# A change to a kernel

A Trainium2 kernel in Tile for eight cores. Each change is traced through the code before it is run; then its result is given, and at the end why.

## The inputs

From the reference program:

~~~python
D_MODEL = 2048
BATCH = 1
SEQ = 256
DEPTH = 1
HEAD_DIM = 128
A_HEADS = 8
DIL_PATTERNS = ((128, 1), (512, 4), (2048, 16))
B_Q_HEADS = 8
B_KV_HEADS = 2
GRID_W = 64
ROPE_THETA = 10000.0
Q_BLOCK = 128
NORM_EPS = 1e-6
PEER_HEADS = 8
PEER_N_KEYS = 128
PEER_N_EXPERTS = PEER_N_KEYS * PEER_N_KEYS
PEER_QUERY_DIM = 256
PEER_TOPK = 16
TOKEN_BLOCK = 128
A_WIDTH = A_HEADS * HEAD_DIM
B_Q_WIDTH = B_Q_HEADS * HEAD_DIM
B_KV_WIDTH = B_KV_HEADS * HEAD_DIM
MIX_WIDTH = A_WIDTH + B_Q_WIDTH
IN_COLS = 3 * A_WIDTH + B_Q_WIDTH + 2 * B_KV_WIDTH
kernel_name = "hybrid_dilated_gqa_peer_encoder"
_drawn_inputs = setup_float32
def setup_float32(seed: int = 0) -> dict:
    key = jax.random.key(0)
    ks = jax.random.split(key, 12)
    f32 = jnp.float32
    x = jax.random.normal(ks[0], (BATCH, SEQ, D_MODEL), f32)
    norm1_g = 1.0 + 0.02 * jax.random.normal(ks[1], (DEPTH, D_MODEL), f32)
    w_in = jax.random.normal(ks[2], (DEPTH, D_MODEL, IN_COLS), f32) * D_MODEL ** -0.5
    q_norm_g = 1.0 + 0.02 * jax.random.normal(ks[3], (DEPTH, HEAD_DIM), f32)
    k_norm_g = 1.0 + 0.02 * jax.random.normal(ks[4], (DEPTH, HEAD_DIM), f32)
    w_out = jax.random.normal(ks[5], (DEPTH, MIX_WIDTH, D_MODEL), f32) * MIX_WIDTH ** -0.5
    norm2_g = 1.0 + 0.02 * jax.random.normal(ks[6], (DEPTH, D_MODEL), f32)
    peer_w_query = jax.random.normal(ks[7], (DEPTH, D_MODEL, PEER_HEADS * PEER_QUERY_DIM), f32) * D_MODEL ** -0.5
    peer_sub_keys = jax.random.normal(ks[8], (DEPTH, PEER_HEADS, 2, PEER_N_KEYS, PEER_QUERY_DIM // 2), f32) * (PEER_QUERY_DIM // 2) ** -0.5
    peer_u = jax.random.normal(ks[9], (DEPTH, PEER_N_EXPERTS, D_MODEL), f32) * D_MODEL ** -0.5
    peer_v = jax.random.normal(ks[10], (DEPTH, PEER_N_EXPERTS, D_MODEL), f32) * PEER_HEADS ** -0.5
    final_norm_g = 1.0 + 0.02 * jax.random.normal(ks[11], (D_MODEL,), f32)
    return {"x": x, "norm1_g": norm1_g, "w_in": w_in, "q_norm_g": q_norm_g,
            "k_norm_g": k_norm_g, "w_out": w_out, "norm2_g": norm2_g,
            "peer_w_query": peer_w_query, "peer_sub_keys": peer_sub_keys,
            "peer_u": peer_u, "peer_v": peer_v, "final_norm_g": final_norm_g}
def setup_float32(seed=0):
    import zlib
    import numpy as np
    out = dict(_drawn_inputs(seed))
    spreads = {}
    factors = {'norm1_g': 3.409,
     'q_norm_g': 7.441,
     'k_norm_g': 8.0,
     'final_norm_g': 8.462,
     'norm2_g': 7.006}
    for name, (base, spread) in spreads.items():
        noise = np.random.default_rng([zlib.crc32(name.encode()), seed]).standard_normal(out[name].shape)
        drawn = base * np.exp(spread * noise) if base else spread * noise
        out[name] = __import__('jax').numpy.asarray(drawn.astype(out[name].dtype))
    for name, factor in factors.items():
        out[name] = (out[name] * factor).astype(out[name].dtype)
    return out
def setup_inputs():
    return {k: jnp.asarray(v).astype(jnp.bfloat16) for k, v in setup_float32(0).items()}
~~~

## The kernel

This version passes the check below. Parts that the changes do not touch are left out, as marked.

~~~python
import math
import ml_dtypes
import numpy as np
import concourse.bass as bass
from concourse import mybir
BF = mybir.dt.bfloat16
F32 = mybir.dt.float32
I32 = mybir.dt.int32
U32 = mybir.dt.uint32
FR = mybir.dt.float32r
A = mybir.AluOpType
AF = mybir.ActivationFunctionType
AX = mybir.AxisListType
G = [list(range(8))]
KB = 1024
EPS = 1e-6
SC = 128 ** -0.5
def input_shard_spec():
    return {
        "peer_u": (None, ("core_a", "core_b", "hbm"), None),
        "peer_v": (None, ("core_a", "core_b", "hbm"), None),
    }
def _consts():
    i = np.arange(128)
    ident = np.eye(128)
    iota = np.tile(i[None, :], (128, 1))
    mask = (i[:, None] // 8 == i[None, :] // 8).astype(np.float32)
    sel = [(i[None, :] == 2 * i[:, None] + j - 128 * h).astype(np.float32) for h in range(2) for j in range(2)]
    cb = np.concatenate([ident, iota, mask] + sel, axis=1).astype(ml_dtypes.bfloat16)
# ... lines 30 to 40 left out
    bias = np.stack([lm - 2.0 ** -(h + 1.0) * d for h in range(8)])
    bias = bias.reshape(8, 2, 128, 256).transpose(0, 2, 1, 3).reshape(8, 128, 512)
    bhi = bias.astype(ml_dtypes.bfloat16)
    bias = np.concatenate([bhi, (bias - bhi.astype(np.float64)).astype(ml_dtypes.bfloat16)], axis=2)
    codes = []
# ... lines 46 to 48 left out
    codes = np.tile(np.array(codes, dtype=np.int32)[None, :], (128, 1))
    return cb, rope, np.ascontiguousarray(bias), np.ascontiguousarray(codes)
SEG = ((0, 1, 16), (1, 2, 8), (2, 4, 5), (4, 8, 3), (8, 16, 1))
MAN = {mybir.EngineType.PE, mybir.EngineType.DVE, mybir.EngineType.Activation}
NC = sum((b - a) * n for a, b, n in SEG)
def exchange(tc, out, in_, stream=None, **kw):
    with tc.collective(replica_groups=G, shared_outs=[out], sems=1, stream=stream) as cc:
        (r,) = cc.sems
        n = cc.remote_dma_broadcast_einops(out, in_, remote_sem=r, **kw)
        cc.wait_inc(r, n, acquire=[out])
def kernel(tc, ins, outs):
# ... lines 60 to 67 left out
    with tc.sbuf_pool(name="big", bufs=1) as big, tc.sbuf_pool(name="sm", bufs=1) as sm, tc.psum_pool(name="ps", bufs=8) as pp:
        def ps(shape=(128, 512), dt=F32):
            return pp.tile(list(shape), dt, name="ps", tag="ps")
        def at(kb, shape, dt, name):
            return big.tile(list(shape), dt, name=name, offset=int(kb * KB))
        def st(shape, dt, name):
            return sm.tile(list(shape), dt, name=name)
        UT = [at(4 * i, [128, 8, 128, 2], BF, f"ut{i}") for i in range(16)]
# ... lines 76 to 92 left out
        bias = at(26, [128, 2, 2, 256], BF, "bias")
# ... lines 94 to 96 left out
        x1t = [at(168 + 4 * t, [128, 8, 2, 128], BF, f"x1t{t}") for t in range(2)]
        cb = st([128, 7, 128], BF, "cb")
        g1n = st([16, 128], BF, "g1n")
        g2c = st([128, 2], BF, "g2c")
        def dep(x, y, sync=True):
            c = mybir.DependencyClass.Sync if sync else mybir.DependencyClass.NoSync
            tc.add_manual_dep(x.ins, y.ins.name, mybir.DependencyInfo(c, mybir.DependencyReason.DATA), reason="order")
# ... lines 104 to 113 left out
        def load_w(w, c0):
            for h in range(4):
                nc.sync.dma_start(out=w[:, 4 * h:4 * h + 4], in_=wi[:, 4 * h:4 * h + 4, bass.ds(pid * 128 + c0, 128)])
# ... lines 117 to 123 left out
        load_w(wva, 2048)
        nc.sync.dma_start(out=bias[:], in_=bias_d[bass.ds(pid, 1)].rearrange("a p (h b c) -> (a p) h b c", h=2, b=2))
        for t in range(2):
            nc.sync.dma_start(out=xs[:, t], in_=ins["x"][0, 128 * t:128 * t + 128, bass.ds(pid * 256, 256)])
# ... lines 128 to 133 left out
        for q in range(8):
            nc.sync.dma_start(out=wq[:, q], in_=wqv[:, q, :, :, bass.ds(pid * 256, 256)])
        nc.sync.dma_start(out=cb[:, 1:7], in_=cbv[:, 1:7])
        def load_u(i, gate=None):
            u = at(64 + 4 * i, [128, 4, 512], BF, f"u{i}")
            ul = ins["peer_u"][0, 128 * i:128 * i + 128].rearrange("(c el) (a f) -> el a c f", el=32, a=4)
            for a in range(4):
                d = nc.sync.dma_start(out=u[32 * a:32 * a + 32], in_=ul[:, a])
                if gate is not None:
                    dep(d, gate)
            return u
        def trans_u(i, u):
            uu = u[:].rearrange("p c f -> p (c f)").bitcast(U32).rearrange("p (c b q i) -> p q c b i", c=4, b=2, q=8)
            nc.vector.transpose(out=UT[i][:].rearrange("p q e j -> p (q e j)").bitcast(U32).rearrange("p (q c e) -> p q c e", q=8, c=4), in_=uu)
        us = [load_u(i) for i in range(1)]
        idb = cb[:, 0]
        idf = st([128, 128], F32, "idf")
        ones = st([128, 128], F32, "ones")
# ... lines 152 to 160 left out
        wzs = st([128, 128], BF, "wzs")
        nc.gpsimd.memset(wzs[:], 0.0)
        def warm(n, src=None):
            p = ps()
            for _ in range(n):
                if src is None:
                    nc.tensor.matmul(p[:], lhsT=wz[:, 0:128], rhs=wz[:], start=True, stop=True)
                else:
                    nc.tensor.matmul(p[:, 0:256], lhsT=wzs[:], rhs=src, start=True, stop=True)
        def rstd_of(ms, name, w=2, eps=True):
            if eps:
                m = st([ms.shape[0], w], F32, name + "m")
                nc.gpsimd.tensor_scalar(out=m[:], in0=ms, scalar1=EPS, scalar2=None, op0=A.add)
                ms = m[:]
            r = st([ms.shape[0], w], F32, name)
            nc.gpsimd.tensor_tensor(out=r[:], in0=ms, in1=nhalf[0:ms.shape[0], 0:w], op=A.pow)
            return r
        def diag(col, name):
            dg = at(24, [128, 2, 128], F32, name + "d") if name == "r1b" else st([128, 2, 128], F32, name + "d")
            for t in range(2):
                nc.vector.tensor_scalar(out=dg[:, t], in0=idf[:], scalar1=col[:, t:t + 1], scalar2=None, op0=A.mult)
            return dg
        def rowcast(col, name, dg):
            p = ps()
            nc.tensor.matmul(p[:, 0:256], lhsT=ones[:], rhs=dg[:].rearrange("p t n -> p (t n)"), start=True, stop=True)
            r = at(42, [128, 256], F32, name) if name == "r1b" else st([128, 256], F32, name)
            nc.scalar.copy(out=r[:], in_=p[:, 0:256])
            return r
# ... lines 189 to 195 left out
        def pt_hi(p, w, n, k):
            for t in range(2):
                nc.tensor.matmul(p[t], lhsT=xhi[:, k, 128 * t:128 * t + 128], rhs=w[:, k], start=k == 0 and t == 0, stop=False, skip_group_check=True)
        def pt_lo(p, w, n, k):
            for t in range(2):
                nc.tensor.matmul(p[t], lhsT=xlo[:, k, 128 * t:128 * t + 128], rhs=w[:, k], start=False, stop=k == 15, skip_group_check=True)
# ... lines 202 to 240 left out
        def hd_pass(p, w, x, first, last):
            for k in range(16):
                nc.tensor.matmul(p[:, 0:256], lhsT=w[:, k], rhs=x[:, k], start=first and k == 0, stop=last and k == 15)
# ... lines 244 to 259 left out
        def rope_tr(i, ropd):
            p = ps()
            for t in range(2):
                nc.tensor.transpose(p[:, 128 * t:128 * t + 128], ropd[:, t], idf[:])
            qt = at(22 + i, [128, 256], FR, f"bT{i}")
            nc.scalar.copy(out=qt[:], in_=p[:, 0:256])
            qkT[i] = qt
        mixr = []
        mo_src = []
        def scores(s, qT, kT, bz):
            for t in range(2):
                if bz:
                    for h in range(2):
                        nc.tensor.matmul(s[t][:, 0:256], lhsT=idb, rhs=bias[:, h, t], start=h == 0, stop=False)
            for t in range(2):
                yield nc.tensor.matmul(s[t][:, 0:256], lhsT=qT[:, 128 * t:128 * t + 128], rhs=kT[:], start=not bz, stop=True)
        def softmax_a(s):
            mx = st([128, 2], F32, "mxB")
            pe = at(20, [128, 2, 256], BF, "peB")
            sm_ = st([128, 2], F32, "smB")
            for t in range(2):
                sv = s[t][:, 0:256]
                nc.vector.tensor_reduce(out=mx[:, t:t + 1], in_=sv, axis=AX.X, op=A.max, negate=True)
            for t in range(2):
                nc.scalar.activation(out=pe[:, t], in_=s[t][:, 0:256], func=AF.Exp, bias=mx[:, t:t + 1], scale=1.0, accum_out=sm_[:, t:t + 1])
            return pe, sm_
        def softmax_b(a, pe, sm_):
            rc = st([128, 2], F32, "rc" + "AB"[a])
            for t in range(2):
                nc.vector.reciprocal(out=rc[:, t:t + 1], in_=sm_[:, t:t + 1])
                nc.vector.tensor_scalar(out=pe[:, t], in0=pe[:, t], scalar1=rc[:, t:t + 1], scalar2=None, op0=A.mult)
        def tr_p(a, pe):
            p = ps((128, 2, 256), BF)
            for t in range(2):
                for kt in range(2):
                    nc.tensor.transpose(p[:, kt, 128 * t:128 * t + 128], pe[:, t, 128 * kt:128 * kt + 128], idb)
            pT = at(59, [128, 2, 256], BF, "pTA") if a == 0 else at(21, [128, 2, 256], BF, "pTB")
            nc.vector.tensor_copy(out=pT[:], in_=p[:])
            return pT
        def attend(a, pT, v):
            name = "AB"[a]
            o = ps()
            for kt in range(2):
                nc.tensor.matmul(o[:, 0:256], lhsT=v[:, kt], rhs=pT[:, kt], start=kt == 0, stop=kt == 1)
            mo = st([128, 256], BF, "mo" + name)
            g = nc.scalar.copy(out=mo[:], in_=o[:, 0:256])
            mo_src.append(mo[:])
            mr = at(128 + 4 * a, [128, 8, 256], BF, "mr" + name)
            exchange(tc, mr[:], mo[:], stream="m" + name, repeat="R p t -> S p R t")
            mixr.append((a, mr))
            return g
# ... lines 311 to 315 left out
        with tc.manual_schedule(engines=MAN):
# ... lines 317 to 343 left out
            sA = [ps(), ps()]
            scA = scores(sA, qaT, kaT, True)
            for k in range(8, 16):
                nc.tensor.matmul(pqa[:, 0:256], lhsT=wqa[:, k], rhs=xlo[:, k], start=False, stop=k == 15)
            nc.vector.tensor_tensor(out=qaT[:], in0=pqa[:, 0:256], in1=r1b[:], op=A.mult)
            pTB = tr_p(1, eB[0])
            for _ in scA:
# ... lines 351 to 355 left out
            for t in range(2):
                nc.vector.tensor_reduce(out=mxA[:, t:t + 1], in_=sA[t][:, 0:256], axis=AX.X, op=A.max, negate=True)
            for t in range(2):
                nc.scalar.activation(out=peA[t][:], in_=sA[t][:, 0:256], func=AF.Exp, bias=mxA[:, t:t + 1], scale=1.0, accum_out=smA[:, t:t + 1])
            gate1 = attend(1, pTB, vb)
            pva = ps()
            for t in range(2):
                for k in range(16):
                    nc.tensor.matmul(pva[:, 128 * t:128 * t + 128], lhsT=xhi[:, k, 128 * t:128 * t + 128], rhs=wva[:, k], start=k == 0, stop=k == 15)
            for t in range(2):
                nc.vector.reciprocal(out=rcA[:, t:t + 1], in_=smA[:, t:t + 1])
                nc.vector.tensor_scalar(out=peA[t][:], in0=peA[t][:], scalar1=rcA[:, t:t + 1], scalar2=None, op0=A.mult)
            for t in range(2):
                nc.scalar.activation(out=va[:, t], in_=pva[:, 128 * t:128 * t + 128], func=AF.Copy, scale=r1[:, t:t + 1])
            mrA = []
            for t in range(2):
# ... lines 372 to 379 left out
                mo = st([128, 128], BF, f"moA{t}")
                gate0 = nc.scalar.copy(out=mo[:], in_=o[:, 0:128])
                mr = at(128 + 2 * t, [128, 8, 128], BF, f"mrA{t}")
                exchange(tc, mr[:], mo[:], stream=f"mA{t}", repeat="R p t -> S p R t")
                mrA.append(mr)
        us += [load_u(i, gate0) for i in range(1, 3)]
        g2f = st([128, 2], F32, "g2f")
        nc.gpsimd.tensor_copy(out=g2f[:], in_=g2c[:])
        iotai = st([128, 128], I32, "iotai")
        nc.gpsimd.iota(iotai[:], pattern=[[1, 128]], base=0, channel_multiplier=0)
        msk = st([128, 3], I32, "msk")
        for c, v in enumerate((-128, -256, 127)):
            nc.gpsimd.iota(msk[:, c:c + 1], pattern=[[0, 1]], base=v, channel_multiplier=0)
        m15 = st([128, 2], I32, "m15")
        for c, v in enumerate((240, 15)):
            nc.gpsimd.iota(m15[:, c:c + 1], pattern=[[0, 1]], base=v, channel_multiplier=0)
        io16 = st([128, 2, 16], F32, "io16")
        for c, v in enumerate((16, 1)):
            nc.gpsimd.iota(io16[:, c], pattern=[[v, 16]], base=0, channel_multiplier=0, allow_small_or_imprecise_dtypes=True)
        codes = st([128, NC], I32, "codes")
        nc.sync.dma_start(out=codes[:], in_=codes_d[:])
        fgb = at(176, [128, 256], BF, "fgb")
        x1b = st([128, 2, 256], BF, "x1b")
        x1q = at(60, [128, 2, 256], BF, "x1q")
        hT = at(144, [128, 16, 256], BF, "hT")
        ohA = at(128, [128, 32, 128], BF, "ohA")
        ohB = at(152, [128, 32, 128], BF, "ohB")
        gr_ = [at(136 + 4 * h, [128, 8, 16, 16], BF, f"grr{h}") for h in range(2)]
        gsth = [at(160 + 4 * h, [128, 8, 16, 16], BF, f"gst{h}") for h in range(2)]
        hh = [at(28 + 4 * h, [128, 16, 128], BF, f"hh{h}") for h in range(2)]
        V = [None] * 16
        def trans(i):
            trans_u(i, us[i])
        x1s = at(177, [128, 8, 2, 256], BF, "x1s")
        NRAW = 4
        def mm(i, p, q0, q1):
            for q in range(q0, q1):
                for j in range(2):
                    if i >= NRAW:
                        nc.tensor.matmul(p[:, 0:256], lhsT=UT[i][:, q, :, j], rhs=x1s[:, q, j], start=(q == 0 and j == 0), stop=(q == 7 and j == 1))
                        continue
                    for t in range(2):
                        nc.tensor.matmul(p[:, 128 * t:128 * t + 128], lhsT=UT[i][:, q, :, j], rhs=x1t[t][:, q, j], start=(q == 0 and j == 0 and t == 0), stop=(q == 7 and j == 1), skip_group_check=True)
        def evac(i, p, r2b):
            if i < NRAW:
                a = sm.tile([128, 256], F32, name="act", bufs=2)
                nc.vector.tensor_tensor(out=a[:], in0=p[:, 0:256], in1=r2b[:], op=A.mult)
                nc.scalar.activation(out=hT[:, i], in_=a[:], func=AF.Gelu_apprx_tanh)
            else:
                nc.scalar.activation(out=hT[:, i], in_=p[:, 0:256], func=AF.Gelu_apprx_tanh)
        def chunk(i, r2b):
            p = ps()
            mm(i, p, 0, 8)
            evac(i, p, r2b)
        with tc.manual_schedule(engines=MAN):
            px = [[ps(), ps()], [ps(), ps()]]
            wos = wo[:].rearrange("p a R (m j) -> p a R j m", j=2)
            xsv = xs[:].rearrange("p t (m j) -> p t j m", j=2)
            mrB = mixr[0][1]
            for t in range(2):
                for j in range(2):
                    nc.tensor.matmul(px[t][j][:, 0:128], lhsT=xsv[:, t, j], rhs=idb, start=True, stop=False)
                    for R in range(8):
                        nc.tensor.matmul(px[t][j][:, 0:128], lhsT=wos[:, 1, R, j], rhs=mrB[:, R, 128 * t:128 * t + 128], start=False, stop=False)
            skp = ps((128, 2, 128), BF)
            skT = st([128, 2, 128], BF, "skT")
            for c in range(2):
                nc.tensor.transpose(skp[:, c], skn[:, c], idb)
            nc.scalar.copy(out=skT[:], in_=skp[:])
            trans(0)
            x1gs = [st([128, 2, 128], BF, f"x1g{t}") for t in range(2)]
            for t in range(2):
                for j in range(2):
                    for R in range(8):
                        nc.tensor.matmul(px[t][j][:, 0:128], lhsT=wos[:, 0, R, j], rhs=mrA[t][:, R], start=False, stop=R == 7)
                nc.vector.tensor_scalar(out=x1gs[t][:, 0], in0=px[t][0][:, 0:128], scalar1=g2f[:, 0:1], scalar2=None, op0=A.mult)
                gate = nc.scalar.activation(out=x1gs[t][:, 1], in_=px[t][1][:, 0:128], func=AF.Copy, scale=g2f[:, 1:2])
                exchange(tc, x1t[t][:], x1gs[t][:], stream=f"x1{t}", repeat="R (x i) j t -> S (R i) x j t", sizes=dict(i=16))
            for t in range(2):
                for j in range(2):
                    nc.scalar.activation(out=x1q[:, j, 128 * t:128 * t + 128], in_=px[t][j][:, 0:128], func=AF.Square, scale=2048 ** -0.5)
            p = ps()
            for t in range(2):
                for j in range(2):
                    nc.tensor.matmul(p[:, t:t + 1], lhsT=x1q[:, j, 128 * t:128 * t + 128], rhs=onb[:], start=j == 0, stop=j == 1)
            ss2p = st([128, 2], F32, "ss2p")
            nc.vector.tensor_scalar(out=ss2p[:], in0=p[:, 0:2], scalar1=EPS / 8, scalar2=None, op0=A.add)
            ss2r = st([128, 8, 2], F32, "ss2r")
            exchange(tc, ss2r[:], ss2p[:], stream="ss", repeat="R p t -> S p R t")
            for t in range(2):
                for j in range(2):
                    nc.vector.tensor_copy(out=x1b[:, j, 128 * t:128 * t + 128], in_=px[t][j][:, 0:128])
            x1r = st([128, 8, 2, 32], BF, "x1r")
            exchange(tc, x1r[:], x1b[:], stream="xr", rearrange="R m j (S t) -> S m R j t")
            us += [load_u(i, gate) for i in range(3, 16)]
            for i in range(1, 4):
                trans(i)
            ss2 = st([128, 2], F32, "ss2")
            nc.vector.tensor_reduce(out=ss2[:], in_=ss2r[:].rearrange("p R t -> p t R"), axis=AX.X, op=A.add)
            r2 = rstd_of(ss2[:], "r2", 2, False)
            x1c = st([128, 2, 32, 8], BF, "x1c")
            for j in range(2):
                nc.gpsimd.tensor_copy(out=x1c[:, j], in_=x1r[:, :, j].rearrange("p c t -> p t c"))
            qTb = at(132, [128, 2, 256], BF, "qTb")
            pq = [ps(), ps()]
            def query(c, t):
                sl = slice(128 * t, 128 * t + 128)
                for q in range(8):
                    for j in range(2):
                        nc.tensor.matmul(pq[c][:, sl], lhsT=wq[:, q, j, 128 * c:128 * c + 128], rhs=x1t[t][:, q, j], start=(q == 0 and j == 0), stop=(q == 7 and j == 1))
                if t == 1:
                    nc.scalar.copy(out=qTb[:, c], in_=pq[c][:, 0:256])
            query(0, 0)
            query(1, 0)
            query(0, 1)
            dg2 = diag(r2, "r2b")
            r2b = rowcast(r2, "r2b", dg2)
            trans(4)
            for q in range(0, 6, 2):
                for t in range(2):
                    nc.gpsimd.tensor_tensor(out=x1s[:, q:q + 2, :, 128 * t:128 * t + 128], in0=x1t[t][:, q:q + 2], in1=r2b[:, 128 * t:128 * t + 128].unsqueeze(1).unsqueeze(1).to_broadcast([128, 2, 2, 128]), op=A.mult)
            query(1, 1)
            trans(5)
            trans(6)
            for t in range(2):
                nc.vector.tensor_tensor(out=x1s[:, 6:8, :, 128 * t:128 * t + 128], in0=x1t[t][:, 6:8], in1=r2b[:, 128 * t:128 * t + 128].unsqueeze(1).unsqueeze(1).to_broadcast([128, 2, 2, 128]), op=A.mult)
            pc = [ps() for _ in range(4)]
            mm(0, pc[0], 0, 4)
            p = ps()
            for t in range(2):
                for c in range(2):
                    nc.tensor.matmul(p[:, 256 * t + 128 * c:256 * t + 128 * c + 128], lhsT=qTb[:, c, 128 * t:128 * t + 128], rhs=skT[:, c], start=True, stop=True)
            mm(0, pc[0], 4, 8)
            sc = at(128, [128, 2, 2, 128], F32, "sc")
            for t in range(2):
                nc.vector.tensor_scalar(out=sc[:, t].rearrange("p c n -> p (c n)"), in0=p[:, 256 * t:256 * t + 256], scalar1=r2[:, t:t + 1], scalar2=None, op0=A.mult)
            for i in range(1, 4):
                mm(i, pc[i], 0, 8)
            sci = sc[:].bitcast(I32).rearrange("p t c n -> p (t c) n")
            nc.vector.tensor_tensor(out=sci, in0=sci, in1=msk[:, 0:1].unsqueeze(2).to_broadcast([128, 4, 128]), op=A.bitwise_and)
            nc.vector.tensor_tensor(out=sci, in0=sci, in1=iotai[:].unsqueeze(1).to_broadcast([128, 4, 128]), op=A.bitwise_or)
            top = st([128, 2, 2, 16], F32, "top")
            scr = st([128, 4, 128], F32, "scr")
            tc4 = [(t, c) for t in range(2) for c in range(2)]
            for t, c in tc4:
                nc.vector.max(out=top[:, t, c, 0:8], in_=sc[:, t, c])
            evac(0, pc[0], r2b)
            for t, c in tc4:
                nc.vector.match_replace(out=scr[:, 2 * t + c], in_to_replace=top[:, t, c, 0:8], in_values=sc[:, t, c], imm_value=-3e38)
            for t, c in tc4:
                nc.vector.max(out=top[:, t, c, 8:16], in_=scr[:, 2 * t + c])
            evac(1, pc[1], r2b)
            idxi = st([128, 2, 2, 16], I32, "idxi")
            idx = st([128, 2, 2, 16], F32, "idx")
            cand = st([128, 2, NC], F32, "cand")
            o = 0
            for a0, a1, nq in SEG:
                na = a1 - a0
                nc.vector.tensor_tensor(
                    out=cand[:, :, o:o + na * nq].rearrange("p t (a b) -> p t a b", a=na),
                    in0=top[:, :, 0, a0:a1].unsqueeze(3).to_broadcast([128, 2, na, nq]),
                    in1=top[:, :, 1, 0:nq].unsqueeze(2).to_broadcast([128, 2, na, nq]), op=A.add)
                o += na * nq
            ci = cand[:].bitcast(I32)
            nc.vector.tensor_tensor(out=ci, in0=ci, in1=msk[:, 1:2].unsqueeze(2).to_broadcast([128, 2, NC]), op=A.bitwise_and)
            nc.vector.tensor_tensor(out=ci, in0=ci, in1=codes[:].unsqueeze(1).to_broadcast([128, 2, NC]), op=A.bitwise_or)
            evac(2, pc[2], r2b)
            best = st([128, 2, 16], F32, "best")
            for t in range(2):
                nc.vector.max(out=best[:, t, 0:8], in_=cand[:, t])
            nbm = st([128, 2], F32, "nbm")
            nc.vector.tensor_scalar(out=nbm[:], in0=best[:, :, 0], scalar1=-1.0, scalar2=None, op0=A.mult)
            for t in range(2):
                nc.vector.match_replace(out=scr[:, t, 0:NC], in_to_replace=best[:, t, 0:8], in_values=cand[:, t], imm_value=-3e38)
            for t in range(2):
                nc.vector.max(out=best[:, t, 8:16], in_=scr[:, t, 0:NC])
            nc.vector.tensor_tensor(out=idxi[:].rearrange("p t c n -> p (t c n)"), in0=top[:].bitcast(I32).rearrange("p t c n -> p (t c n)"), in1=msk[:, 2:3].to_broadcast([128, 64]), op=A.bitwise_and)
            nc.vector.tensor_copy(out=idx[:], in_=idxi[:])
            gz = st([128, 2], F32, "gz")
            ge = st([128, 2, 16], F32, "ge")
            nc.scalar.activation(out=gz[:, 0:1], in_=nhalf[:, 0:1], func=AF.Exp)
            for t in range(2):
                nc.scalar.activation(out=ge[:, t], in_=best[:, t], func=AF.Exp, bias=nbm[:, t:t + 1], scale=1.0, accum_out=gz[:, t:t + 1])
            for i in range(4, 6):
                chunk(i, r2b)
            pqi = st([128, 2, 2, 16], I32, "pqi")
            pqf = st([128, 2, 2, 16], F32, "pqf")
            for c in range(2):
                nc.vector.tensor_tensor(out=pqi[:, c], in0=best[:].bitcast(I32), in1=m15[:, c:c + 1].unsqueeze(2).to_broadcast([128, 2, 16]), op=A.bitwise_and)
            nc.vector.tensor_copy(out=pqf[:], in_=pqi[:])
            L = st([128, 2, 48], F32, "L")
            eq = at(130, [128, 2, 2, 16, 16], F32, "eq")
            for t, c in tc4:
                nc.vector.tensor_tensor(out=eq[:, c, t], in0=pqf[:, c, t].unsqueeze(2).to_broadcast([128, 16, 16]), in1=io16[:, c].unsqueeze(1).to_broadcast([128, 16, 16]), op=A.is_equal)
            evac(3, pc[3], r2b)
            for t, c in tc4:
                nc.vector.tensor_tensor(out=eq[:, c, t], in0=eq[:, c, t], in1=idx[:, t, c].unsqueeze(1).to_broadcast([128, 16, 16]), op=A.mult)
            gr = st([128, 2], F32, "gr")
            nc.vector.reciprocal(out=gr[:], in_=gz[:])
            for t in range(2):
                nc.vector.tensor_scalar(out=L[:, t, 32:48], in0=ge[:, t], scalar1=gr[:, t:t + 1], scalar2=None, op0=A.mult)
            for c in range(2):
                nc.vector.tensor_reduce(out=L[:, :, 16 * c:16 * c + 16], in_=eq[:, c], axis=AX.X, op=A.add)
            p6 = ps()
            mm(6, p6, 0, 8)
            p = ps()
            for t in range(2):
                nc.tensor.transpose(p[0:48, 128 * t:128 * t + 128], L[:, t], idf[:])
            LT = at(134, [48, 256], F32, "LT")
            gate2 = nc.scalar.copy(out=LT[:], in_=p[0:48, 0:256])
            evac(6, p6, r2b)
            Lr = st([128, 3, 32], F32, "Lr")
            exchange(tc, Lr[:], LT[:], stream="L", rearrange="R (a j) (S t) -> S (R j) a t", sizes=dict(a=3))
            for i in range(7, 10):
                trans(i)
                chunk(i, r2b)
            for i in range(16):
                V[i] = at(64 + 4 * i, [128, 2048], BF, f"v{i}")
            def load_v(i, h, g):
                d = nc.sync.dma_start(out=V[i][:, 1024 * h:1024 * h + 1024], in_=ins["peer_v"][0, 128 * i:128 * i + 128, 1024 * h:1024 * h + 1024])
                dep(d, g)
            nLr = st([128, 2, 32], F32, "nLr")
            nc.gpsimd.tensor_scalar(out=nLr[:], in0=Lr[:, 1:3], scalar1=-1.0, scalar2=None, op0=A.mult)
            for b in range(8):
                for k, t in enumerate(range(4 * b, 4 * b + 4)):
                    nc.vector.tensor_scalar(out=ohA[:, t], in0=cb[:, 1], scalar1=Lr[:, 0, t:t + 1], scalar2=None, op0=A.is_equal)
                    if k == 0:
                        ab = sm.tile([128, 128], BF, name="ab", bufs=2)
                        nc.scalar.activation(out=ab[:], in_=cb[:, 1], func=AF.Abs, bias=nLr[:, 0, t:t + 1])
                        nc.scalar.activation(out=ohB[:, t], in_=ab[:], func=AF.Relu, bias=Lr[:, 2, t:t + 1], scale=nLr[:, 1, t:t + 1])
                    else:
                        e = nc.vector if k == 2 else nc.gpsimd
                        e.tensor_scalar(out=ohB[:, t], in0=cb[:, 1], scalar1=Lr[:, 1, t:t + 1], scalar2=Lr[:, 2, t:t + 1], op0=A.is_equal, op1=A.mult)
                if b % 2 == 1:
                    trans(9 + b // 2 + 1)
            for b in range(8):
                if b in (2, 4, 6):
                    chunk(9 + b // 2, r2b)
                p = ps((128, 4, 128))
                for t in range(4):
                    nc.tensor.matmul(p[:, t], lhsT=ohB[:, 4 * b + t], rhs=ohA[:, 4 * b + t], start=True, stop=True)
                gate3 = nc.scalar.copy(out=gsth[b // 4][:].rearrange("p s i t -> p t s i")[:, 4 * (b % 4):4 * (b % 4) + 4], in_=p[:].rearrange("p t (s i) -> p t s i", s=8))
                if b % 4 == 3:
                    exchange(tc, gr_[b // 4][:], gsth[b // 4][:], stream=f"G{b // 4}", rearrange="R p S i t -> S p R i t")
            for i in range(14, 16):
                trans(i)
            for i in range(13, 16):
                chunk(i, r2b)
            for i in range(16):
                load_v(i, 0, gate2)
            nc.sync.dma_start(out=fgb[:], in_=ins["final_norm_g"][:].rearrange("(c f) -> c f", c=8).partition_broadcast(16))
            for i in range(16):
                load_v(i, 1, gate3)
            T = (16, 8, 8)
            T0 = (0, 16, 24)
            part0 = [at(20 + 2 * g, [128, 8, 16, 8], BF, f"part0{g}") for g in range(2)]
# ... lines 636 to 639 left out
            mkf = at(36, [128, 128], F32, "mkf")
            nc.vector.tensor_copy(out=mkf[:], in_=cb[:, 2])
            yss = st([128, 3], F32, "yss")
            yr = [at(4 * h, [8 * T[h], 8, 256], BF, f"yr{h}") for h in range(3)]
            def hmul(h):
                for i in range(16):
                    o = hh[h][:, i]
                    o = o.rearrange("p (R t) -> p R t", R=8) if h == 0 else o.rearrange("p (a R t) -> p R a t", a=2, R=8)
                    a0, a1 = hT[:, i].rearrange("p (R t) -> p R t", R=8)[:, :, 16 * h:16 * h + 16], gr_[h][:, :, i]
                    if h:
                        a0, a1 = a0.rearrange("p R (a t) -> p R a t", a=2), a1.rearrange("p R (a t) -> p R a t", a=2)
                    nc.vector.tensor_tensor(out=o, in0=a0, in1=a1, op=A.mult)
            po0 = [part0[g][:].rearrange("p s t c -> p c (s t)") for g in range(2)]
            po3 = [part12[g][:].rearrange("p a s t c -> p c (a s t)") for g in range(2)]
# ... lines 654 to 665 left out
            def send(h, g):
                src = part0[g][:] if h == 0 else part[h][g]
                exchange(tc, pr[h][g][:], src, stream=f"p{g}", rearrange="R p S t c -> S p R t c")
            def ysum(h, g):
                yo = y[h][0:8 * T[h], 128 * g:128 * g + 128]
                for j in range(2):
                    nc.tensor.matmul(yo, lhsT=x1c[:, j, T0[h]:T0[h] + T[h]].rearrange("p t c -> p (t c)"), rhs=cb[:, 3 + 2 * g + j], start=j == 0, stop=False)
                for R in range(8):
                    nc.tensor.matmul(yo, lhsT=pr[h][g][:, R].rearrange("p t c -> p (t c)"), rhs=idb, start=False, stop=R == 7)
            def fin1(h):
                n = 8 * T[h]
                ysq = at(37 + h, [128, 256], F32, f"ysq{h}")
                nc.scalar.activation(out=ysq[0:n], in_=y[h][0:n, 0:256], func=AF.Square, scale=2048 ** -0.5, accum_out=yss[0:n, h:h + 1])
            def fin2(h):
                n = 8 * T[h]
                p = ps()
                nc.tensor.matmul(p[0:n, 0:1], lhsT=mkf[0:n, 0:n], rhs=yss[0:n, h:h + 1], start=True, stop=True)
                yt = st([n, 1], F32, f"yt{h}")
                nc.vector.tensor_scalar(out=yt[:], in0=p[0:n, 0:1], scalar1=EPS, scalar2=None, op0=A.add)
                r3 = rstd_of(yt[:], f"r3{h}", 1, False)
                yo = at(40 + 0.5 * h, [n, 256], BF, f"yo{h}")
                nc.vector.scalar_tensor_tensor(out=yo[:], in0=y[h][0:n, 0:256], scalar=r3[:, 0:1], in1=fgb[0:n], op0=A.mult, op1=A.mult)
                exchange(tc, yr[h][:], yo[:], stream="y", repeat="R p f -> S p R f")
# ... lines 689 to 728 left out
~~~

## The check

Each version is built for the chip and then run in the instruction-level simulator with its race detector on. The run must end, and the outputs must be finite and agree with the reference within bounds. A version can fail by a data race, a semaphore race, a deadlock, NaN or inf, wrong values, a read of memory that it has not written, or a refusal by the build. The simulator fills memory that was never written with NaN and refuses most reads of bytes that still belong to an earlier tile. Tile gives a tile its slot at its first write; tiles of one tag take their slots in the order in which the code first writes them, while other ready work may be reordered; a deadlock over slots is found when the kernel is built.

## Change 1, to the kernel above

~~~diff
--- before.py
+++ after.py
@@ -145,7 +145,7 @@
         def trans_u(i, u):
             uu = u[:].rearrange("p c f -> p (c f)").bitcast(U32).rearrange("p (c b q i) -> p q c b i", c=4, b=2, q=8)
             nc.vector.transpose(out=UT[i][:].rearrange("p q e j -> p (q e j)").bitcast(U32).rearrange("p (q c e) -> p q c e", q=8, c=4), in_=uu)
-        us = [load_u(i) for i in range(1)]
+        us = [load_u(0)]
         idb = cb[:, 0]
         idf = st([128, 128], F32, "idf")
         ones = st([128, 128], F32, "ones")
@@ -358,6 +358,7 @@
             for t in range(2):
                 nc.scalar.activation(out=peA[t][:], in_=sA[t][:, 0:256], func=AF.Exp, bias=mxA[:, t:t + 1], scale=1.0, accum_out=smA[:, t:t + 1])
             gate1 = attend(1, pTB, vb)
+            us += [load_u(1, gate1)]
             pva = ps()
             for t in range(2):
                 for k in range(16):
@@ -382,7 +383,7 @@
                 mr = at(128 + 2 * t, [128, 8, 128], BF, f"mrA{t}")
                 exchange(tc, mr[:], mo[:], stream=f"mA{t}", repeat="R p t -> S p R t")
                 mrA.append(mr)
-        us += [load_u(i, gate0) for i in range(1, 3)]
+        us += [load_u(2, gate0)]
         g2f = st([128, 2], F32, "g2f")
         nc.gpsimd.tensor_copy(out=g2f[:], in_=g2c[:])
         iotai = st([128, 128], I32, "iotai")
@@ -393,17 +394,18 @@
         m15 = st([128, 2], I32, "m15")
         for c, v in enumerate((240, 15)):
             nc.gpsimd.iota(m15[:, c:c + 1], pattern=[[0, 1]], base=v, channel_multiplier=0)
-        io16 = st([128, 2, 16], F32, "io16")
+        iok = st([128, 2, 16, 16], BF, "iok")
         for c, v in enumerate((16, 1)):
-            nc.gpsimd.iota(io16[:, c], pattern=[[v, 16]], base=0, channel_multiplier=0, allow_small_or_imprecise_dtypes=True)
+            nc.gpsimd.iota(iok[:, c], pattern=[[v, 16], [0, 16]], base=0, channel_multiplier=0, allow_small_or_imprecise_dtypes=True)
         codes = st([128, NC], I32, "codes")
         nc.sync.dma_start(out=codes[:], in_=codes_d[:])
         fgb = at(176, [128, 256], BF, "fgb")
         x1b = st([128, 2, 256], BF, "x1b")
         x1q = at(60, [128, 2, 256], BF, "x1q")
         hT = at(144, [128, 16, 256], BF, "hT")
-        ohA = at(128, [128, 32, 128], BF, "ohA")
-        ohB = at(152, [128, 32, 128], BF, "ohB")
+        ohA = at(128, [128, 4, 128, 8], BF, "ohA")
+        ohB = at(152, [128, 4, 128, 8], BF, "ohB")
+        io8 = at(52, [128, 128, 8], BF, "io8")
         gr_ = [at(136 + 4 * h, [128, 8, 16, 16], BF, f"grr{h}") for h in range(2)]
         gsth = [at(160 + 4 * h, [128, 8, 16, 16], BF, f"gst{h}") for h in range(2)]
         hh = [at(28 + 4 * h, [128, 16, 128], BF, f"hh{h}") for h in range(2)]
@@ -446,7 +448,9 @@
             for c in range(2):
                 nc.tensor.transpose(skp[:, c], skn[:, c], idb)
             nc.scalar.copy(out=skT[:], in_=skp[:])
+            nc.scalar.copy(out=io8[:], in_=cb[:, 1].unsqueeze(2).to_broadcast([128, 128, 8]))
             trans(0)
+            trans(1)
             x1gs = [st([128, 2, 128], BF, f"x1g{t}") for t in range(2)]
             for t in range(2):
                 for j in range(2):
@@ -458,6 +462,7 @@
             for t in range(2):
                 for j in range(2):
                     nc.scalar.activation(out=x1q[:, j, 128 * t:128 * t + 128], in_=px[t][j][:, 0:128], func=AF.Square, scale=2048 ** -0.5)
+            trans(2)
             p = ps()
             for t in range(2):
                 for j in range(2):
@@ -468,18 +473,13 @@
             exchange(tc, ss2r[:], ss2p[:], stream="ss", repeat="R p t -> S p R t")
             for t in range(2):
                 for j in range(2):
-                    nc.vector.tensor_copy(out=x1b[:, j, 128 * t:128 * t + 128], in_=px[t][j][:, 0:128])
+                    nc.scalar.copy(out=x1b[:, j, 128 * t:128 * t + 128], in_=px[t][j][:, 0:128])
             x1r = st([128, 8, 2, 32], BF, "x1r")
             exchange(tc, x1r[:], x1b[:], stream="xr", rearrange="R m j (S t) -> S m R j t")
-            us += [load_u(i, gate) for i in range(3, 16)]
-            for i in range(1, 4):
-                trans(i)
+            us += [load_u(i, gate) for i in range(3, 12)]
             ss2 = st([128, 2], F32, "ss2")
             nc.vector.tensor_reduce(out=ss2[:], in_=ss2r[:].rearrange("p R t -> p t R"), axis=AX.X, op=A.add)
             r2 = rstd_of(ss2[:], "r2", 2, False)
-            x1c = st([128, 2, 32, 8], BF, "x1c")
-            for j in range(2):
-                nc.gpsimd.tensor_copy(out=x1c[:, j], in_=x1r[:, :, j].rearrange("p c t -> p t c"))
             qTb = at(132, [128, 2, 256], BF, "qTb")
             pq = [ps(), ps()]
             def query(c, t):
@@ -492,45 +492,43 @@
             query(0, 0)
             query(1, 0)
             query(0, 1)
+            query(1, 1)
             dg2 = diag(r2, "r2b")
+            pc = [ps() for _ in range(4)]
+            mm(0, pc[0], 0, 3)
+            p = ps()
+            for t in range(2):
+                for c in range(2):
+                    nc.tensor.matmul(p[:, 256 * t + 128 * c:256 * t + 128 * c + 128], lhsT=qTb[:, c, 128 * t:128 * t + 128], rhs=skT[:, c], start=True, stop=True)
+            sci = at(128, [128, 4, 128], I32, "sc")
+            sc = sci[:].bitcast(F32)
             r2b = rowcast(r2, "r2b", dg2)
-            trans(4)
-            for q in range(0, 6, 2):
+            for q in range(0, 8, 2):
                 for t in range(2):
                     nc.gpsimd.tensor_tensor(out=x1s[:, q:q + 2, :, 128 * t:128 * t + 128], in0=x1t[t][:, q:q + 2], in1=r2b[:, 128 * t:128 * t + 128].unsqueeze(1).unsqueeze(1).to_broadcast([128, 2, 2, 128]), op=A.mult)
-            query(1, 1)
-            trans(5)
-            trans(6)
-            for t in range(2):
-                nc.vector.tensor_tensor(out=x1s[:, 6:8, :, 128 * t:128 * t + 128], in0=x1t[t][:, 6:8], in1=r2b[:, 128 * t:128 * t + 128].unsqueeze(1).unsqueeze(1).to_broadcast([128, 2, 2, 128]), op=A.mult)
-            pc = [ps() for _ in range(4)]
-            mm(0, pc[0], 0, 4)
-            p = ps()
-            for t in range(2):
-                for c in range(2):
-                    nc.tensor.matmul(p[:, 256 * t + 128 * c:256 * t + 128 * c + 128], lhsT=qTb[:, c, 128 * t:128 * t + 128], rhs=skT[:, c], start=True, stop=True)
-            mm(0, pc[0], 4, 8)
-            sc = at(128, [128, 2, 2, 128], F32, "sc")
-            for t in range(2):
-                nc.vector.tensor_scalar(out=sc[:, t].rearrange("p c n -> p (c n)"), in0=p[:, 256 * t:256 * t + 256], scalar1=r2[:, t:t + 1], scalar2=None, op0=A.mult)
+            x1c = st([128, 2, 32, 8], BF, "x1c")
+            for j in range(2):
+                nc.gpsimd.tensor_copy(out=x1c[:, j], in_=x1r[:, :, j].rearrange("p c t -> p t c"))
+            nc.vector.scalar_tensor_tensor(out=sci[:], in0=p[:].bitcast(I32).rearrange("p (a n) -> p a n", a=4), scalar=msk[:, 0:1], in1=iotai[:].unsqueeze(1).to_broadcast([128, 4, 128]), op0=A.bitwise_and, op1=A.bitwise_or)
+            mm(0, pc[0], 3, 8)
             for i in range(1, 4):
                 mm(i, pc[i], 0, 8)
-            sci = sc[:].bitcast(I32).rearrange("p t c n -> p (t c) n")
-            nc.vector.tensor_tensor(out=sci, in0=sci, in1=msk[:, 0:1].unsqueeze(2).to_broadcast([128, 4, 128]), op=A.bitwise_and)
-            nc.vector.tensor_tensor(out=sci, in0=sci, in1=iotai[:].unsqueeze(1).to_broadcast([128, 4, 128]), op=A.bitwise_or)
             top = st([128, 2, 2, 16], F32, "top")
             scr = st([128, 4, 128], F32, "scr")
             tc4 = [(t, c) for t in range(2) for c in range(2)]
             for t, c in tc4:
-                nc.vector.max(out=top[:, t, c, 0:8], in_=sc[:, t, c])
-            evac(0, pc[0], r2b)
+                nc.vector.max(out=top[:, t, c, 0:8], in_=sc[:, 2 * t + c])
+            trans(3)
             for t, c in tc4:
-                nc.vector.match_replace(out=scr[:, 2 * t + c], in_to_replace=top[:, t, c, 0:8], in_values=sc[:, t, c], imm_value=-3e38)
+                nc.vector.match_replace(out=scr[:, 2 * t + c], in_to_replace=top[:, t, c, 0:8], in_values=sc[:, 2 * t + c], imm_value=-3e38)
             for t, c in tc4:
                 nc.vector.max(out=top[:, t, c, 8:16], in_=scr[:, 2 * t + c])
-            evac(1, pc[1], r2b)
+            evac(0, pc[0], r2b)
             idxi = st([128, 2, 2, 16], I32, "idxi")
-            idx = st([128, 2, 2, 16], F32, "idx")
+            nc.vector.tensor_tensor(out=idxi[:].rearrange("p t c n -> p (t c n)"), in0=top[:].bitcast(I32).rearrange("p t c n -> p (t c n)"), in1=msk[:, 2:3].to_broadcast([128, 64]), op=A.bitwise_and)
+            idr = at(54, [128, 2, 2, 16, 16], BF, "idr")
+            for c in range(2):
+                nc.scalar.copy(out=idr[:, c], in_=idxi[:, :, c].unsqueeze(3).to_broadcast([128, 2, 16, 16]))
             cand = st([128, 2, NC], F32, "cand")
             o = 0
             for a0, a1, nq in SEG:
@@ -541,95 +539,120 @@
                     in1=top[:, :, 1, 0:nq].unsqueeze(2).to_broadcast([128, 2, na, nq]), op=A.add)
                 o += na * nq
             ci = cand[:].bitcast(I32)
-            nc.vector.tensor_tensor(out=ci, in0=ci, in1=msk[:, 1:2].unsqueeze(2).to_broadcast([128, 2, NC]), op=A.bitwise_and)
-            nc.vector.tensor_tensor(out=ci, in0=ci, in1=codes[:].unsqueeze(1).to_broadcast([128, 2, NC]), op=A.bitwise_or)
-            evac(2, pc[2], r2b)
+            nc.vector.scalar_tensor_tensor(out=ci, in0=ci, scalar=msk[:, 1:2], in1=codes[:].unsqueeze(1).to_broadcast([128, 2, NC]), op0=A.bitwise_and, op1=A.bitwise_or)
+            evac(1, pc[1], r2b)
+            trans(4)
             best = st([128, 2, 16], F32, "best")
             for t in range(2):
                 nc.vector.max(out=best[:, t, 0:8], in_=cand[:, t])
             nbm = st([128, 2], F32, "nbm")
-            nc.vector.tensor_scalar(out=nbm[:], in0=best[:, :, 0], scalar1=-1.0, scalar2=None, op0=A.mult)
+            nc.vector.scalar_tensor_tensor(out=nbm[:], in0=best[:, :, 0], scalar=-1.0, in1=r2[:], op0=A.mult, op1=A.mult)
             for t in range(2):
                 nc.vector.match_replace(out=scr[:, t, 0:NC], in_to_replace=best[:, t, 0:8], in_values=cand[:, t], imm_value=-3e38)
             for t in range(2):
                 nc.vector.max(out=best[:, t, 8:16], in_=scr[:, t, 0:NC])
-            nc.vector.tensor_tensor(out=idxi[:].rearrange("p t c n -> p (t c n)"), in0=top[:].bitcast(I32).rearrange("p t c n -> p (t c n)"), in1=msk[:, 2:3].to_broadcast([128, 64]), op=A.bitwise_and)
-            nc.vector.tensor_copy(out=idx[:], in_=idxi[:])
+            evac(2, pc[2], r2b)
             gz = st([128, 2], F32, "gz")
             ge = st([128, 2, 16], F32, "ge")
             nc.scalar.activation(out=gz[:, 0:1], in_=nhalf[:, 0:1], func=AF.Exp)
             for t in range(2):
-                nc.scalar.activation(out=ge[:, t], in_=best[:, t], func=AF.Exp, bias=nbm[:, t:t + 1], scale=1.0, accum_out=gz[:, t:t + 1])
-            for i in range(4, 6):
-                chunk(i, r2b)
+                nc.scalar.activation(out=ge[:, t], in_=best[:, t], func=AF.Exp, bias=nbm[:, t:t + 1], scale=r2[:, t:t + 1], accum_out=gz[:, t:t + 1])
             pqi = st([128, 2, 2, 16], I32, "pqi")
-            pqf = st([128, 2, 2, 16], F32, "pqf")
+            pqf = st([128, 2, 2, 16], BF, "pqf")
             for c in range(2):
                 nc.vector.tensor_tensor(out=pqi[:, c], in0=best[:].bitcast(I32), in1=m15[:, c:c + 1].unsqueeze(2).to_broadcast([128, 2, 16]), op=A.bitwise_and)
             nc.vector.tensor_copy(out=pqf[:], in_=pqi[:])
             L = st([128, 2, 48], F32, "L")
-            eq = at(130, [128, 2, 2, 16, 16], F32, "eq")
-            for t, c in tc4:
-                nc.vector.tensor_tensor(out=eq[:, c, t], in0=pqf[:, c, t].unsqueeze(2).to_broadcast([128, 16, 16]), in1=io16[:, c].unsqueeze(1).to_broadcast([128, 16, 16]), op=A.is_equal)
+            eq = at(130, [128, 2, 2, 16, 16], BF, "eq")
+            trans(5)
+            for c in range(2):
+                nc.vector.tensor_tensor(out=eq[:, c], in0=pqf[:, c].unsqueeze(2).to_broadcast([128, 2, 16, 16]), in1=iok[:, c].unsqueeze(1).to_broadcast([128, 2, 16, 16]), op=A.is_equal)
+            eqf = eq[:].rearrange("p c t a k -> p (c t a k)")
+            nc.vector.tensor_tensor(out=eqf, in0=eqf, in1=idr[:].rearrange("p c t a k -> p (c t a k)"), op=A.mult)
             evac(3, pc[3], r2b)
-            for t, c in tc4:
-                nc.vector.tensor_tensor(out=eq[:, c, t], in0=eq[:, c, t], in1=idx[:, t, c].unsqueeze(1).to_broadcast([128, 16, 16]), op=A.mult)
+            eq4 = eq[:].rearrange("p c t a k -> p (c t) (a k)")
+            for w in (128, 64, 32):
+                nc.vector.tensor_tensor(out=eq4[:, :, 0:w], in0=eq4[:, :, 0:w], in1=eq4[:, :, w:2 * w], op=A.add)
+            nc.vector.tensor_tensor(out=L[:].rearrange("p t (a k) -> p a t k", a=3)[:, 0:2], in0=eq[:, :, :, 0], in1=eq[:, :, :, 1], op=A.add)
             gr = st([128, 2], F32, "gr")
             nc.vector.reciprocal(out=gr[:], in_=gz[:])
             for t in range(2):
                 nc.vector.tensor_scalar(out=L[:, t, 32:48], in0=ge[:, t], scalar1=gr[:, t:t + 1], scalar2=None, op0=A.mult)
-            for c in range(2):
-                nc.vector.tensor_reduce(out=L[:, :, 16 * c:16 * c + 16], in_=eq[:, c], axis=AX.X, op=A.add)
-            p6 = ps()
-            mm(6, p6, 0, 8)
+            trans(6)
+            trans(7)
+            chunk(4, r2b)
+            p5 = ps()
+            mm(5, p5, 0, 4)
             p = ps()
             for t in range(2):
                 nc.tensor.transpose(p[0:48, 128 * t:128 * t + 128], L[:, t], idf[:])
             LT = at(134, [48, 256], F32, "LT")
             gate2 = nc.scalar.copy(out=LT[:], in_=p[0:48, 0:256])
-            evac(6, p6, r2b)
+            mm(5, p5, 4, 8)
+            evac(5, p5, r2b)
             Lr = st([128, 3, 32], F32, "Lr")
             exchange(tc, Lr[:], LT[:], stream="L", rearrange="R (a j) (S t) -> S (R j) a t", sizes=dict(a=3))
-            for i in range(7, 10):
-                trans(i)
-                chunk(i, r2b)
+            us += [load_u(i, gate2) for i in range(12, 16)]
+            chunk(6, r2b)
             for i in range(16):
                 V[i] = at(64 + 4 * i, [128, 2048], BF, f"v{i}")
             def load_v(i, h, g):
                 d = nc.sync.dma_start(out=V[i][:, 1024 * h:1024 * h + 1024], in_=ins["peer_v"][0, 128 * i:128 * i + 128, 1024 * h:1024 * h + 1024])
-                dep(d, g)
+                if g is not None:
+                    dep(d, g)
             nLr = st([128, 2, 32], F32, "nLr")
             nc.gpsimd.tensor_scalar(out=nLr[:], in0=Lr[:, 1:3], scalar1=-1.0, scalar2=None, op0=A.mult)
-            for b in range(8):
-                for k, t in enumerate(range(4 * b, 4 * b + 4)):
-                    nc.vector.tensor_scalar(out=ohA[:, t], in0=cb[:, 1], scalar1=Lr[:, 0, t:t + 1], scalar2=None, op0=A.is_equal)
-                    if k == 0:
+            Lb = st([128, 3, 32], BF, "Lb")
+            nc.vector.tensor_copy(out=Lb[:], in_=Lr[:])
+            def onehots(b):
+                sl = slice(8 * b, 8 * b + 8)
+                nc.vector.tensor_tensor(out=ohA[:, b], in0=io8[:], in1=Lb[:, 0, sl].unsqueeze(1).to_broadcast([128, 128, 8]), op=A.is_equal)
+                nc.vector.tensor_tensor(out=ohB[:, b, :, 4:8], in0=io8[:, :, 4:8], in1=Lb[:, 1, 8 * b + 4:8 * b + 8].unsqueeze(1).to_broadcast([128, 128, 4]), op=A.is_equal)
+                nc.vector.tensor_tensor(out=ohB[:, b, :, 4:8], in0=ohB[:, b, :, 4:8], in1=Lb[:, 2, 8 * b + 4:8 * b + 8].unsqueeze(1).to_broadcast([128, 128, 4]), op=A.mult)
+                for k in range(4):
+                    t = 8 * b + k
+                    if k < 2:
                         ab = sm.tile([128, 128], BF, name="ab", bufs=2)
                         nc.scalar.activation(out=ab[:], in_=cb[:, 1], func=AF.Abs, bias=nLr[:, 0, t:t + 1])
-                        nc.scalar.activation(out=ohB[:, t], in_=ab[:], func=AF.Relu, bias=Lr[:, 2, t:t + 1], scale=nLr[:, 1, t:t + 1])
+                        nc.scalar.activation(out=ohB[:, b, :, k], in_=ab[:], func=AF.Relu, bias=Lr[:, 2, t:t + 1], scale=nLr[:, 1, t:t + 1])
                     else:
-                        e = nc.vector if k == 2 else nc.gpsimd
-                        e.tensor_scalar(out=ohB[:, t], in0=cb[:, 1], scalar1=Lr[:, 1, t:t + 1], scalar2=Lr[:, 2, t:t + 1], op0=A.is_equal, op1=A.mult)
-                if b % 2 == 1:
-                    trans(9 + b // 2 + 1)
-            for b in range(8):
-                if b in (2, 4, 6):
-                    chunk(9 + b // 2, r2b)
-                p = ps((128, 4, 128))
-                for t in range(4):
-                    nc.tensor.matmul(p[:, t], lhsT=ohB[:, 4 * b + t], rhs=ohA[:, 4 * b + t], start=True, stop=True)
-                gate3 = nc.scalar.copy(out=gsth[b // 4][:].rearrange("p s i t -> p t s i")[:, 4 * (b % 4):4 * (b % 4) + 4], in_=p[:].rearrange("p t (s i) -> p t s i", s=8))
-                if b % 4 == 3:
-                    exchange(tc, gr_[b // 4][:], gsth[b // 4][:], stream=f"G{b // 4}", rearrange="R p S i t -> S p R i t")
-            for i in range(14, 16):
+                        nc.gpsimd.tensor_scalar(out=ohB[:, b, :, k], in0=cb[:, 1], scalar1=Lr[:, 1, t:t + 1], scalar2=Lr[:, 2, t:t + 1], op0=A.is_equal, op1=A.mult)
+            def gmm(b):
+                for u in range(2):
+                    p = ps((128, 4, 128))
+                    for t in range(4):
+                        nc.tensor.matmul(p[:, t], lhsT=ohB[:, b, :, 4 * u + t], rhs=ohA[:, b, :, 4 * u + t], start=True, stop=True)
+                    t0 = 8 * (b % 2) + 4 * u
+                    nc.scalar.copy(out=gsth[b // 2][:].rearrange("p s i t -> p t s i")[:, t0:t0 + 4], in_=p[:].rearrange("p t (s i) -> p t s i", s=8))
+                if b % 2:
+                    exchange(tc, gr_[b // 2][:], gsth[b // 2][:], stream=f"G{b // 2}", rearrange="R p S i t -> S p R i t")
+            onehots(0)
+            trans(8)
+            chunk(7, r2b)
+            onehots(1)
+            trans(9)
+            chunk(8, r2b)
+            gmm(0)
+            onehots(2)
+            trans(10)
+            chunk(9, r2b)
+            gmm(1)
+            onehots(3)
+            trans(11)
+            chunk(10, r2b)
+            gmm(2)
+            trans(12)
+            chunk(11, r2b)
+            gmm(3)
+            for i in range(13, 16):
                 trans(i)
-            for i in range(13, 16):
+            for i in range(12, 16):
                 chunk(i, r2b)
             for i in range(16):
-                load_v(i, 0, gate2)
+                load_v(i, 0, None)
             nc.sync.dma_start(out=fgb[:], in_=ins["final_norm_g"][:].rearrange("(c f) -> c f", c=8).partition_broadcast(16))
             for i in range(16):
-                load_v(i, 1, gate3)
+                load_v(i, 1, None)
             T = (16, 8, 8)
             T0 = (0, 16, 24)
             part0 = [at(20 + 2 * g, [128, 8, 16, 8], BF, f"part0{g}") for g in range(2)]
~~~

### Trace

1. Hunks in order.
 - `us = [load_u(0)]`: same load. `load_u(1, gate1)` issues tile `u1` (68-72 KiB) inside the first printed manual block; `u2` stays on `gate0`.
 - `iok` [128,2,16,16] BF replaces `io16`; `ohA`/`ohB` become [128,4,128,8]; new `io8` at 52 KiB.
 - ACT writes `io8`; `trans(1)` and `trans(2)` move earlier; the `x1b` copies move to ACT; `u3..u11` load on `gate`.
 - `query(1,1)`, `pc`, the score matmuls, `rowcast`, `x1s` and `x1c` are reordered; all of `x1s` is on GpSimd.
 - `sci` is written straight from PSUM by one `scalar_tensor_tensor`; the r2 scaling moves to `nbm` and `ge`.
 - `idr` at 54 KiB; `eq` becomes BF; `pqf` becomes BF; the reduction becomes an add tree.
 - `u12..u15` load on `gate2`; `onehots`/`gmm` replace the two loops; the V loads lose their gates.

2. Gates and list order. `attend` returns `g`, the `nc.scalar.copy` into `mo`, so `gate1` is an instruction. `us` grows as 0, 1, 2, then 3..11, then 12..15. `trans(1)` reads `us[1]`, `trans(2)` reads `us[2]`, and `trans(12)` comes after the append of 12..15. Every index exists before use.

3. Placement of `io8` and `idr`. `io8` is 128*8*2 = 2048 B at 52-54 KiB; `idr` is 2*2*16*16*2 = 2048 B at 54-56 KiB. `UT[13]` is 4 KiB at 52-56, so both share it. Does `trans(13)` overwrite them too early? The last reader of `io8` is `onehots(3)` on DVE, and `idr` is read by the `eqf` multiply on DVE. `trans(13)` is later in the same manual DVE order, after `gmm(3)`, and Tile tracks the release of the overlapped tiles. This closes. Which earlier tiles lie at 52-56 is in left-out lines and is not guessed.

4. Earlier DVE transposes. `trans(1)` writes 4-8 KiB before the `x1gs` scaling; `trans(2)` writes 8-12 after it. Could an overlapped tile with a late reader stall DVE? Among the printed tiles at these offsets, only the `UT` tiles and the late `yr` sit there; the homes of `wq` and `wo` are left out. On the printed lines, `u1` depends on `gate1` and `u2` on `gate0`, both ACT copies in the earlier block. No cycle is shown.

5. PSUM slots (8, one tag). First writes run px 4, `skp`, the ss2 tile, pq 2: eight. The ninth is `pc[0]`, which needs a release. `skp` is freed by the `skT` copy. The px tiles are freed by the `x1b` copies, now on ACT behind Square; these wait on no later PE work. Then come the score tile, the rowcast tile and `pc[1..3]`. Live at most: pc 4, score, rowcast, and pq until the `qTb` copies, which precede the score matmuls. That is within eight.

6. PE waiting on rowcast. The matmul needs `dg2` (DVE), which needs `r2` (GpSimd) and `ss2` (DVE). `dg2` precedes the score `scalar_tensor_tensor` on DVE, and `ss2r` needs `ss2p` from every core. No instruction ahead of `dg2` waits on PE work behind rowcast. The chain ends.

7. Score select. `p` holds column block 256t+128c, which is block 2t+c of the [128,4,128] view. The old tile was [2,2,128]; the new reads use `sc[:, 2 * t + c]`, the same block. The operands are one PSUM tensor, `msk[:, 0:1]` I32 and `iotai` from SBUF. The Trainium skill's PSUM page allows one PSUM tensor input to a VectorE instruction, and its page on DVE scalars says a 4-byte pointer scalar reaches the lane as raw bits in bit-vector mode. So the AND with -128 and OR with `iotai` are exact. The output is 4-byte SBUF.

8. Scaling moved. Is the ranking preserved without r2? `r2` is a per-token power of -0.5, hence positive, and partition p of block t is one token, so ordering and candidate sums scale together. `nbm` = best0 * -1 * r2, and `ge` = exp(r2*best - r2*best0), as before up to low-bit tags. The fill -3e38 stays below raw scores.

9. The index decode. In `eq[:, c]`, `pqf[:, c].unsqueeze(2)` varies on the last axis k (the selected slot) and `iok[:, c]` varies on a (value 16a or a). `idr[:, c]` is `idxi[t, c, a]` spread over k, so the product holds idx at the matching a. The tree adds halves of the flat (a k) = 256: w=128 folds a 8..15 on 0..7, w=64 folds 4..7, and w=32 folds 2..3, leaving a 0 and 1. The last add reads `eq[:, :, :, 0]` and `[..., 1]`, shape [128,2,2,16], in c, t, k order. The target view "p a t k" with `[:, 0:2]` puts c=0 in columns 0..15 and c=1 in 16..31, as before. Values reach 240 and 127, exact in bf16, with one nonzero per sum. In-place adds write only the element they read at the same index.

10. `idxi` moved up. It is written by DVE after both `max` passes fill `top`; the ACT copies into `idr` follow. `idr` is fully written by c = 0 and 1 before the multiply. `eq` at 130-132 ends below `qTb` at 132; `sc` ends at 130.

11. One-hots. `ohA[:, b]` compares `io8` (value n along axis 1) with `Lb[:, 0, 8b..8b+7]`. Columns 4..7 of `ohB` come from DVE by equality then multiply; 0,1 from ACT as relu(w - w|n-idx|); 2,3 from GpSimd. For b=0, all eight columns are written; b=3 covers tokens 24..31. `Lb` rounds w to bf16, which the old BF `ohB` store did as well. The three engines write disjoint elements, and the matmuls in `gmm` carry Tile dependencies on each.

12. `gmm`. Tokens 8b+4u+t go to `gsth[b // 2]` at 8*(b%2)+4u: b=1, u=1 gives 12..15, b=2, u=0 gives 0 of tile 1, and b=3, u=1 gives 12..15. Each exchange follows the fourth group of its half, so all 16 tokens are written. The four `start=True` matmuls of a bank are each complete alone; the skill's PSUM page says the flag clears bits, not data, so earlier columns stay.

13. `ohA` at 128-136 covers `sc`, `eq`, `qTb` and `LT`. Can the first write precede the send from `LT`? The send is a tracked read of `LT`, whose bytes must be released; `Lb` also needs the received `Lr`.

14. Chunk order. `trans(7)` comes before `chunk(4)` and `chunk(7)`; trans 8..12 each precede their chunk; `trans(13..15)` precede `chunk(13..15)`. `x1s` is filled for q 0,2,4,6 in pairs, both t, before `chunk(4)`. `evac(2)` reuses the first `act` slot, freed by gelu 0, which ACT runs before it. All sixteen `hT` rows are written.

15. Ungated V loads. `V[i]` covers `u[i]`, whose only reader is `trans(i)`. Could a load land early? Release of `u[i]` still orders it; the gates were only timing.

16. Space. `iok` adds 1024 B and `Lb` 192 B; `io16` (128), `idx` (256) and half of `pqf` (128) go. Growth is about 0.7 KiB; the total cannot be formed.

17. Forecast: no fault follows from the printed lines. The riskiest new access is `io8`/`idr` inside `UT[13]`, closed by `trans(13)` standing after `onehots(3)` on the same engine under Tile's release. What remains is the unseen early layout around 4-12 and 52-56 KiB, where a late reader would appear as a deadlock. A pass is expected.

Verdict before the run: it passes the check (chance of passing: 77 in 100).

### Result

The version read memory that it had not written, or went out of bounds.

~~~text
concourse.bass_interp.WorkerFailure: Worker process crashed during simulation: 1 (exit code 1), 2 (exit code 1), 3 (exit code 1), 4 (exit code 1), 5 (exit code 1), 6 (exit code 1), 7 (exit code 1), 8 (exit code 1)
Worker 1 raised RuntimeError: Attempt to read data for sbuf tensor ut3_113 (id: 9) accessed memory that's uninitialized
(The other workers' errors are in this exception's `raised`, and on stderr.)
~~~

## Trying a fix

The message says that all eight workers failed; worker 1 names `ut3_113`, the tile `UT[3]`, and an uninitialized read. Its only writer is `trans(3)`. The change deleted `for i in range(1, 4): trans(i)` and put `trans(3)` after the first `max` loop. But `for i in range(1, 4): mm(i, pc[i], 0, 8)` still stands above that, so `mm(3, ...)` reads `UT[3]` while no write has been recorded; Tile then has no write for the read to wait on. A repair must put `trans(3)` before `mm(3)` in program order. Moving the matmul down keeps both the DVE order and the PE order that the change chose, since no PE instruction stands between. Every other printed `trans(i)` precedes its `mm` or `chunk`.

~~~diff
--- before.py
+++ after.py
@@ -512,5 +512,5 @@
             nc.vector.scalar_tensor_tensor(out=sci[:], in0=p[:].bitcast(I32).rearrange("p (a n) -> p a n", a=4), scalar=msk[:, 0:1], in1=iotai[:].unsqueeze(1).to_broadcast([128, 4, 128]), op0=A.bitwise_and, op1=A.bitwise_or)
             mm(0, pc[0], 3, 8)
-            for i in range(1, 4):
+            for i in range(1, 3):
                 mm(i, pc[i], 0, 8)
             top = st([128, 2, 2, 16], F32, "top")
@@ -520,4 +520,5 @@
                 nc.vector.max(out=top[:, t, c, 0:8], in_=sc[:, 2 * t + c])
             trans(3)
+            mm(3, pc[3], 0, 8)
             for t, c in tc4:
                 nc.vector.match_replace(out=scr[:, 2 * t + c], in_to_replace=top[:, t, c, 0:8], in_values=sc[:, 2 * t + c], imm_value=-3e38)
~~~

`mm(3)` now follows the write of `UT[3]` and waits for it. PE waits on DVE there, but `trans(3)` needs only `u3` and the score selection, whose matmuls stand earlier on PE, so no cycle arises. `pc[3]` keeps its place in the order of first PSUM writes, and no space is added. The remaining risk is a second fault that the first hid: a race, wrong values from the new decode or one-hots, or a left-out tile. Chance of passing: 85 in 100.

The patched version passed the check.

The pass confirms that the read of `UT[3]` ahead of its write was the fault, and that no second one lay behind it for the check; the patched version was not run on a chip. The patch cures it. PE now waits at `mm(3, ...)` for DVE; by the same rule, `trans(3)` above the loop would also order the read. The forecast's "needs only `u3` and the score selection" is too narrow: `trans(3)` also follows earlier DVE work such as `diag(r2, "r2b")`, and its write waits for the last use of any earlier tile at 12-16 KiB. The early layout there is in left-out lines, so that part of the argument rests on the pass.

## Why change 1 failed

Of the writes, Tile makes a read wait only for those that the code makes before it. Tile builds its dependencies in the order in which the code issues the instructions, so a write further down cannot hold back an earlier read. Before the change, `trans(0)` to `trans(3)` all stood above the queries, hence above these matmuls.

A chip would be harmed too: PE would multiply whatever bytes lay at 12-16 KiB, and `hT[:, 3]` would be wrong.

The trace in hindsight. Step 14 stopped short. It checked "`trans(7)` comes before `chunk(4)` and `chunk(7)`; trans 8..12 each precede their chunk", and so covered only reads through `chunk` and none by a direct `mm`. Tile 3 was never paired with its reader. Step 2 checked that `us[i]` exists before `trans(i)`, but not that `UT[i]` is written before `mm(i)`. Steps 1 and 4 followed `trans(1)` and `trans(2)` as moved earlier and left out that `trans(3)` moved later.

The diff printed both lines: the context `for i in range(1, 4):` with `mm(i, pc[i], 0, 8)` and, some lines below, `trans(3)` as an added line. Listing each `trans(i)` beside the first `mm(i, ...)` would have shown it.

Step 17's "no fault follows from the printed lines" did not hold, and its residual worry, a deadlock from unseen layout, pointed away from the fault. Steps 5 and 6 decide nothing here, and they hold in the patched version, which passed.

To carry over. When a change moves the writers of an indexed family of tiles, pair each index's write with its first read in code order, including reads made by direct calls outside the usual helper.
